# A change to a kernel

A Trainium2 kernel in raw Bass. Each change is traced through the code before it is run; then its result is given, and at the end why.

## The inputs

From the reference program:

~~~python
D_MODEL = 1024
BATCH = 1
SEQ = 256
DEPTH = 2
GRID_W = 64
CTX_LEN = 256
N_FOURIER_GROUPS = 4
FOURIER_GROUP_DIM = D_MODEL // 8
FOURIER_WIDTH = N_FOURIER_GROUPS * FOURIER_GROUP_DIM
N_SGU_HEADS = 4
SGU_HEAD_DIM = D_MODEL // 8
SGU_WIDTH = N_SGU_HEADS * SGU_HEAD_DIM
CHUNK = 128
EVEN_IN_WIDTH = FOURIER_WIDTH + 2 * SGU_WIDTH
EVEN_OUT_WIDTH = FOURIER_WIDTH + SGU_WIDTH
NA_HEADS = 16
NA_HEAD_DIM = D_MODEL // NA_HEADS
WIN_H = 8
WIN_W = 16
D_FF = 2816
CONV_W = 3
N_MOD = 6
EPS = 1e-6
NEG_INF = -1e30
N_EVEN = (DEPTH + 1) // 2
N_ODD = DEPTH // 2
DEPTH_2 = 1
HEAD_DIM = 64
DIL_GROUPS = ((128, 1), (512, 4), (2048, 16))
DIL_HEADS = 4
DIL_WIDTH = len(DIL_GROUPS) * DIL_HEADS * HEAD_DIM
DIL_OUT = DIL_HEADS * HEAD_DIM
SWA_Q_HEADS = 16
SWA_KV_HEADS = 2
SWA_REP = SWA_Q_HEADS // SWA_KV_HEADS
SWA_WINDOW = 128
SWA_Q_WIDTH = SWA_Q_HEADS * HEAD_DIM
SWA_KV_WIDTH = SWA_KV_HEADS * HEAD_DIM
N_ALIBI_HEADS = SWA_Q_HEADS + len(DIL_GROUPS) * DIL_HEADS
TOP_K = 4
def setup_inputs(seed=0):
    out = dict(first_inputs(seed))
    for name, value in second_inputs(seed + 1).items():
        if name != "x":
            out[name + "_2"] = value
    return out
def setup_inputs(seed=0):
    import zlib
    import numpy as np
    out = dict(_drawn_inputs(seed))
    spreads = {}
    factors = {'odd_q_g': 8.0,
     'odd_k_g': 6.639,
     'odd_rpb': 8.0,
     'ffn_conv_b': 4.31,
     'sinks_2': 4.992,
     'router_b_2': 2.901,
     'b_gate_2': 8.0,
     'b_up_2': 8.0,
     'b_down_2': 6.484,
     'ln2_b_2': 2.842}
    for name, (base, spread) in spreads.items():
        noise = np.random.default_rng([zlib.crc32(name.encode()), seed]).standard_normal(out[name].shape)
        drawn = base * np.exp(spread * noise) if base else spread * noise
        out[name] = __import__('jax').numpy.asarray(drawn.astype(out[name].dtype))
    for name, factor in factors.items():
        out[name] = (out[name] * factor).astype(out[name].dtype)
    return out
~~~

## The kernel

This version passes the check below. Parts that the changes do not touch are left out, as marked.

~~~python
from contextlib import ExitStack
import numpy as np
import concourse.bass as bass
from concourse import mybir
F32 = mybir.dt.float32
I32 = mybir.dt.int32
U32 = mybir.dt.uint32
ALU = mybir.AluOpType
ACT = mybir.ActivationFunctionType
AX = mybir.AxisListType.X
ADD, MULT, SUB, MAX, MIN = ALU.add, ALU.mult, ALU.subtract, ALU.max, ALU.min
P = 128
D = 1024
KC = D // P
L = 256
FF = 2816
FC = FF // P
NE = 32
CAP = 64
NOV = 4 * L // CAP
SLOT = 4096
NSLOT = 6
BIGNEG = -1.0e30
# ... lines 24 to 37 stand in the diff
    return np.exp2(-8.0 * h / 28).astype(np.float32)
class Line:
    def __init__(self, sem):
        self.sem, self.n, self.items = sem, 0, []
    def do(self, fn, *waits):
        self.n += 1
        self.items.append((list(flat(waits)), fn, self.sem, 1))
        return (self.sem, self.n)
    def go(self, fn, *waits):
        self.items.append((list(flat(waits)), fn, None, 0))
    def dma(self, fn, sem, count, *waits):
        self.items.append((list(flat(waits)), fn, sem, 16))
        return (sem, count)
    def now(self):
        return (self.sem, self.n)
def flat(waits):
    for w in waits:
# ... lines 55 to 60 left out
def emit(eng, items, seen):
    for item in items:
        waits, fn, sem, inc = item
        for s, v in flat(waits):
# ... lines 65 to 68 left out
        if sem is not None:
            ins.then_inc(sem, inc)
def build(nc, a, out):
    ctx = ExitStack()
    with ctx:
        def sb(name, shape, dt=F32):
            return ctx.enter_context(nc.sbuf_tensor(name, shape, dt))
        def sem(name):
            return ctx.enter_context(nc.semaphore(name))
        ps = [ctx.enter_context(nc.psum_tensor(f"ps{i}", [P, 512], F32)) for i in range(8)]
        ring = sb("ring", [P, NSLOT * SLOT])
        xT = sb("xT", [P, KC, 512])
        hT = sb("hT", [P, KC, 512])
        big = sb("big", [P, 12288])
        cols = sb("cols", [P, NCOLS])
        konst = sb("konst", [P, NK])
        bc = sb("bc", [P, NB])
        ones = sb("ones", [P, P])
        onesd = sb("onesd", [P, P])
# ... lines 88 to 96 stand in the diff
        s_x, s_c1, s_c2, s_c3 = sem("s_x"), sem("s_c1"), sem("s_c2"), sem("s_c3")
        s_late, s_out, s_fin, s_tail = sem("s_late"), sem("s_out"), sem("s_fin"), sem("s_tail")
        def col(name, i=0, n=1):
            return cols[:, COLS[name] + i:COLS[name] + i + n]
        ident = konst[:, 0:128]
        def view(base, off, *dims):
            n = int(np.prod(dims))
            v = base[:, off:off + n]
            if len(dims) == 2:
                return v.rearrange("p (a b) -> p a b", a=dims[0])
            if len(dims) == 3:
                return v.rearrange("p (a b c) -> p a b c", a=dims[0], b=dims[1])
            return v
        def tt(q, o, x, y, op, *w):
            return q.do(lambda e: e.tensor_tensor(o, x, y, op), *w)
        def ts(q, o, x, s1, v2, op0, op1, *w):
            if op1 is None:
                return q.do(lambda e: e.tensor_scalar(o, x, s1, None, op0), *w)
            return q.do(lambda e: e.tensor_scalar(o, x, s1, v2, op0, op1), *w)
        def stt(q, o, x, s, y, op0, op1, *w):
            return q.do(lambda e: e.scalar_tensor_tensor(o, x, s, y, op0, op1), *w)
        def cp(q, o, x, *w):
            if q is AC:
                return q.do(lambda e: e.copy(o, x), *w)
            return q.do(lambda e: e.tensor_copy(o, x), *w)
        def act(o, x, f, *w, bias=0.0, scale=1.0, acc=None):
            if acc is None:
                return AC.do(lambda e: e.activation(o, x, f, bias=bias, scale=scale), *w)
            return AC.do(lambda e: e.activation(o, x, f, bias=bias, scale=scale, accum_out=acc), *w)
        def red(o, x, op, *w):
            return DVE.do(lambda e: e.tensor_reduce(o, x, AX, op), *w)
        def recip(o, x, *w):
            return DVE.do(lambda e: e.reciprocal(o, x), *w)
        def fill(q, o, v):
            return q.do(lambda e: e.memset(o, v))
        def mm(o, pairs, *w, start=True, stop=True, check=False):
            n = len(pairs)
            for i, (l, r) in enumerate(pairs):
                def fn(e, l=l, r=r, i=i):
                    return e.matmul(o, l, r, start=start and i == 0, stop=stop and i == n - 1,
                                    skip_group_check=check)
                if i < n - 1:
                    PE.go(fn, *(w if i == 0 else ()))
                else:
                    t = PE.do(fn, *(w if i == 0 else ()))
            return t
        def tr(o, x, *w):
            k = x.shape[0]
            return PE.do(lambda e: e.transpose(o, x, ident[0:k, 0:k]), *w)
        class Banks:
            def __init__(self):
                self.i, self.free, self.held = 0, [[] for _ in range(8)], set()
            def take(self, hold=False):
                while self.i in self.held:
                    self.i = (self.i + 1) % 8
                b = self.i
                self.i = (b + 1) % 8
                if hold:
                    self.held.add(b)
                return b, ps[b], self.free[b]
            def drop(self, b, *tokens):
                self.held.discard(b)
                self.free[b] = list(tokens)
        banks = Banks()
# ... lines 161 to 169 stand in the diff
                    self.count[k] += 16
                    fn = src if callable(src) else (lambda e, s: e.dma_start(s[0], s[1]))
                    if callable(src):
                        t = SP.dma(lambda e, d=dst, f=src: f(e, d), s_slot[k], self.count[k], *self.free[k])
                    else:
                        t = SP.dma(lambda e, d=dst, s=src: e.dma_start(d, s), s_slot[k], self.count[k],
                                   *self.free[k])
                self.free[k] = []
# ... lines 178 to 183 stand in the diff
            return k, v[0], t
        t_x = AC.dma(lambda e: e.dma_start(xT[:, :, :], a["xT"].rearrange("p (k t) -> p k t", k=KC)), s_x, 16)
        t_cols = AC.dma(lambda e: e.dma_start(cols[:, :], a["cols"]), s_c1, 16)
        t_konst = AC.dma(lambda e: e.dma_start(konst[:, :], a["konst"]), s_c2, 16)
        t_bc = AC.dma(lambda e: e.dma_start(bc[:, :], a["rows"].to_broadcast([P, NB])), s_c3, 16)
        fill(PO, ones[:, :], 1.0)
# ... lines 190 to 217 stand in the diff
            for k in range(KC):
                sq = ptb[k % 2][:, 0:T]
                t = act(sq, xT[:, k, 0:T], ACT.Square, x_ready[k], sq_free[k % 2])
                tm = PE.do(lambda e, sq=sq, k=k: e.matmul(pt[:, 0:T], onesd[:, :], sq, start=k == 0,
                                                          stop=k == KC - 1), t, free, t_fill)
                sq_free[k % 2] = tm
            r = wk[2][:, 0:T]
            t = act(r, pt[:, 0:T], ACT.Sqrt, tm, wkf.get(2), bias=epsc[:, 0:1])
            banks.free[b] = [t]
            t = recip(r, r, t)
            got = []
            for k in range(KC):
# ... lines 230 to 238 stand in the diff
            return got
        sqf, wkf = {}, {}
# ... lines 241 to 251 stand in the diff
        vN = view(big, 4096, 4, 512)
        Bc = view(big, 6144, 16, 256)
        aT = view(big, 10240, 4, 512)
        k, wt, t = wtile(a["even_w_in"], 0, 512)
        t_f = []
        for c in range(4):
            b, pt, free = banks.take()
            tm = mm(pt[:, :], [(wt[:, kc, P * c:P * c + P], hT[:, kc, :]) for kc in range(KC)], t, h_ready, free)
            tv = cp(DVE, fT[:, c, :], pt[:, :], tm)
# ... lines 261 to 272 stand in the diff
            b, pt, free = banks.take()
            tm = mm(pt[:, :], [(wt[:, kc, P * c:P * c + P], hT[:, kc, :]) for kc in range(KC)], t, h_ready, free)
            ta = act(uT[:, c, :], pt[:, :], ACT.Gelu_apprx_tanh, tm)
            banks.free[b] = [ta]
            t_u.append(ta)
        wring.done(k, tm)
        k, wt, t = wtile(a["even_w_in"], 1024, 512)
        t_v = []
        for n in range(4):
            b, pt, free = banks.take()
            tm = mm(pt[:, :], [(hT[:, kc, P * n:P * n + P], wt[:, kc, :]) for kc in range(KC)], t, h_ready, free)
            ta = act(vN[:, n, :], pt[:, :], ACT.Gelu_apprx_tanh, tm)
# ... lines 285 to 287 left out
            tq = tt(DVE, sq, v3, v3, MULT, ta, wkf.get(n % 2))
            tq = red(sm[n][:, 0:4], sq, ADD, tq)
            wkf[n % 2] = tq
            tq = act(sm[n][:, 4:8], sm[n][:, 0:4], ACT.Sqrt, tq, t_fill, bias=epsc[:, 0:1], scale=1.0 / P)
            tq = recip(sm[n][:, 4:8], sm[n][:, 4:8], tq)
# ... lines 293 to 298 stand in the diff
                b, pt, free = banks.take()
                for i in range(2):
                    tm = mm(pt[:, 256 * i:256 * i + 256], [(fT[:, g, P * (n + i):P * (n + i) + P], dftc)],
                            t_f[g], t_dft, free)
                tv = cp(DVE, Bc[:, 4 * g + n:4 * g + n + 2, :], pt[:, :].rearrange("p (i c) -> p i c", i=2), tm)
# ... lines 304 to 306 left out
        for g in range(4):
# ... lines 308 to 314 left out
            ta = cp(AC, aT[:, g, :], pt[:, :], tm)
# ... lines 316 to 318 left out
        for g in range(4):
# ... lines 320 to 322 left out
            bs = bc[:, P * g:P * g + P].unsqueeze(1).to_broadcast([P, 4, P])
            s = wk[g % 2][:, 0:512]
            tv = tt(DVE, s.rearrange("p (n q) -> p n q", n=4), pt[:, :].rearrange("p (n q) -> p n q", n=4), bs, ADD,
                    tm, t_bc, wkf.get(g % 2))
            banks.free[b] = [tv]
            tv = tt(DVE, uT[:, g, :], uT[:, g, :], s, MULT, tv, t_u[g])
# ... lines 329 to 334 stand in the diff
                b, pt, free = banks.take()
                src = [aT[:, g, :] for g in range(4)] + [uT[:, g, :] for g in range(4)]
                tm = mm(pt[:, :], [(wt[:, kc, P * c:P * c + P], src[kc]) for kc in range(KC)], t, t_a, free)
# ... lines 338 to 344 stand in the diff
            down = a["ffn_w_down"][l].rearrange("(k p) n -> p k n", p=P)
            t_g, tmp_free = [], [wkf.get(0), wkf.get(1), wkf.get(2)]
            for i in range(FC // 2):
                k, (wg, wv), t = wring.load([(0, (KC, 256), up[:, :, 256 * i:256 * i + 256]),
                                             (2048, (KC, 256), up[:, :, FF + 256 * i:FF + 256 * i + 256])])
                for c in range(2):
                    j = 2 * i + c
                    bg, pg, fg = banks.take()
                    bv, pv, fv = banks.take()
                    tg = mm(pg[:, 0:T], [(wg[:, kc, P * c:P * c + P], hT[:, kc, 0:T]) for kc in range(KC)],
# ... lines 355 to 359 left out
                    ta = act(x, pg[:, 0:T], ACT.Identity, tg, tmp_free[j % 3], bias=col("cb", 22 * l + j), scale=w[1])
                    td = stt(DVE, x3[:, :, 1:L], p3[:, :, 0:L - 1], w[0], x3[:, :, 1:L], MULT, ADD, ta)
                    td = stt(DVE, x3[:, :, 0:L - 1], p3[:, :, 1:L], w[2], x3[:, :, 0:L - 1], MULT, ADD, td)
                    banks.free[bg] = [td]
                    ta = act(x, x, ACT.Silu, td)
                    td = tt(DVE, gT[:, j, :], x, pv[:, 0:T], MULT, ta, tv, big_free)
                    banks.free[bv] = [td]
# ... lines 367 to 372 stand in the diff
                bt = [banks.take() for _ in range(2)]
                for n in range(2):
                    k, (wt,), t = wring.load([(0, (11, 256), down[:, 11 * n:11 * n + 11, 256 * i:256 * i + 256])])
                    for c in range(2):
                        _, pt, free = bt[c]
                        tm = mm(pt[:, 0:T], [(wt[:, m, P * c:P * c + P], gT[:, 11 * n + m, :]) for m in range(11)],
                                t, t_g[11 * n:11 * n + 11], free, start=n == 0, stop=n == 1)
                        if n == 1:
# ... lines 381 to 390 stand in the diff
        vv = view(big, 6144, 4, D)
        def head_norm(dst, pt, tm, g, n):
            i = hn[0] % 2
            hn[0] += 1
# ... lines 395 to 438 left out
        t_hfree = tm
# ... lines 440 to 445 left out
        def softmax_rows(S, w, tS, mx_given=None):
# ... lines 447 to 522 left out
        t_hfree, t_last = ffn(1, L)
# ... lines 524 to 553 left out
        for at, w in ((0, 512), (512, 256)):
# ... lines 555 to 564 left out
        k, wt, t = wtile(w2, 3328, 256)
# ... lines 566 to 583 left out
        t_sg = [chunks(3584 + D * i, D, sg[i], lambda o, p, tm: act(o, p, ACT.Sigmoid, tm, t_hd)) for i in range(2)]
# ... lines 585 to 687 left out
        b, pt, free = banks.take()
        tm = mm(pt[:, 0:L], [(onesd[:, :], xs[kc]) for kc in range(KC)], x_ready, free)
# ... lines 690 to 692 left out
        for kc in range(KC):
# ... lines 694 to 699 left out
        banks.free[b] = [t_xc[-1]]
        r = wk[2][:, 0:L]
        t = act(r, p2[:, 0:L], ACT.Sqrt, tv, wkf.get(2), bias=epsc[:, 1:2])
        banks.free[b2] = [t]
        t = recip(r, r, t)
        t_y = []
        for kc in range(KC):
            t1 = tt(DVE, xs[kc], xs[kc], r, MULT, t, t_xc[kc])
            t_y.append(act(xs[kc], xs[kc], ACT.Identity, t1, bias=col("l1b", kc), scale=col("l1g", kc)))
        t_free = [AC.now(), DVE.now(), PE.now(), PO.now()]
        yN = view(big, 0, 2, D)
        bdn = big[0:NE, 2048:3072]
        l2g, l2b = big[:, 3072:4096], big[:, 4096:5120]
        rw = view(big, 5120, KC, NE)
        lg = view(big, 5376, 2, NE)
        oh = view(big, 5440, 2, 4, NE)
        gk = view(big, 5696, 2, 4, NE)
        Mt = view(big, 5952, 2, NE)
        G = view(big, 6016, 2, NE)
        pos = view(big, 6080, 2, NE)
# ... lines 720 to 741 stand in the diff
                b, pt, free = banks.take()
                for c in range(4):
                    tm = tr(pt[:, P * c:P * c + P], xs[4 * i + c][:, P * n:P * n + P], t_y, free)
                t = cp(AC, yN[:, n, 512 * i:512 * i + 512], pt[:, :], tm, t_free)
                banks.free[b] = [t]
                t_yN.append(t)
# ... lines 748 to 754 stand in the diff
        iota = konst[:, 384:448]
        for n in range(2):
            v8, i4, nm, ex, sm_, rc = (top[:, n, 0:8], top[:, n, 8:16], top[:, n, 16:17], top[:, n, 20:24],
                                       top[:, n, 24:25], top[:, n, 25:26])
            i8 = topi[:, 8 * n:8 * n + 8]
            t1 = DVE.do(lambda e, v8=v8, n=n: e.max(v8, lg[:, n, :]), t)
            t2 = DVE.do(lambda e, v8=v8, n=n, i8=i8: e.max_index(i8, v8, lg[:, n, :]), t1)
            t2 = cp(DVE, i4, i8, t2)
            t1 = ts(DVE, nm, v8[:, 0:1], -1.0, None, MULT, None, t1)
            t1 = act(ex, v8[:, 0:4], ACT.Exp, t1, bias=nm, acc=sm_)
            t1 = recip(rc, sm_, t1)
            t1 = ts(DVE, ex, ex, rc, None, MULT, None, t1)
# ... lines 767 to 771 left out
        t_G = [t4, t5]
        tri = konst[:, 128:256]
        b, pt, free = banks.take()
        mm(pt[:, 0:NE], [(tri, Mt[:, 0, :])], t_G, free)
        tm = mm(pt[:, NE:2 * NE], [(ones[:, :], Mt[:, 0, :]), (tri, Mt[:, 1, :])])
        t = stt(DVE, pos, pt[:, 0:64].rearrange("p (n e) -> p n e", n=2), 1.0, Mt, ADD, MULT, tm)
        banks.free[b] = [t]
        t_pos = ts(DVE, pos, pos, -1.0, None, ADD, None, t)
        b, pt, free = banks.take()
# ... lines 781 to 783 left out
        banks.free[b] = [t_GT]
        b, pt, free = banks.take()
# ... lines 786 to 788 left out
        tm = mm(pt[0:NE, 0:16], [(Mt[:, n, :], ov[:, 512:528]) for n in range(2)], t_G, t_n, free)
# ... lines 790 to 795 left out
        tm = mm(pt[0:NE, 64:80], [(tri[0:NE, 0:NE], ext)], t)
# ... lines 797 to 799 left out
        t1 = tt(DVE, le[:, 0:16], inc, konst[0:NE, 512:528], ALU.is_le, t)
        t1 = tt(DVE, le[:, 16:32], le[:, 0:16], ext, MULT, t1)
        mm(pt[:, 128:160], [(ones[0:NE, :], le)], t1)
        tm = mm(pt[:, 160:176], [(ones[0:NE, :], ext)])
        ovE, ovB = ov[:, 144:160], ov[:, 160:176]
        t = cp(DVE, ov[:, 144:192], pt[:, 128:176], tm)
# ... lines 806 to 937 stand in the diff
                q.items.append(("if", None, i, body))
        for n in range(2):
            for i in range(2):
                def fn(e, n=n, i=i):
                    return e.matmul(acc[n][i][:, :], GT[:, P * n:P * n + P], bdn[:, 512 * i:512 * i + 512],
                                    start=False, stop=True, skip_group_check=True)
# ... lines 944 to 967 left out
        SP.items.append(("wait", (s_out, 32)))
# ... lines 969 to 991 left out
def constants():
    f = np.float32
    kon = np.zeros((P, NK), f)
    kon[:, 0:128] = np.eye(P)
    i = np.arange(P)
    kon[:, 128:256] = i[:, None] < i[None, :]
    kon[:, 256:384] = (i[:, None] // 64 == i[None, :] // 64) / 64.0
    kon[:, 384:448] = np.arange(64)[None, :]
    qc, kc = i % 64, np.arange(64)
# ... lines 1001 to 1006 stand in the diff
    n = 1.0 / np.sqrt(float(L * P))
    dft = np.concatenate([np.cos(ang_c) * n, -np.sin(ang_c) * n], 1)
    fold = lambda m: m.reshape(2, P, L).transpose(1, 0, 2).reshape(P, 2 * L)
    dft = np.concatenate([dft, fold(np.cos(ang_l)), fold(np.sin(ang_l))], 1).astype(f)
# ... lines 1011 to 1016 left out
def kernel(**inputs):
# ... lines 1018 to 1020 left out
    x = {k: np.asarray(v) for k, v in inputs.items()}
    asc = np.ascontiguousarray
    def tocols(v):
        return v.reshape(-1, P).T
    cpair = np.stack([x["c"][0].reshape(KC, P), x["c_ctx"].reshape(KC, P)], 1)
# ... lines 1026 to 1032 stand in the diff
    z = x["odd_rpb"][0].reshape(16, -1)[:, win[:, None] + np.arange(ZW)[None, :]]
    arrays = {
        "xT": xt, "cols": np.concatenate(cols, 1),
        "rows": np.concatenate([x["even_b_s"].reshape(1, -1), x["router_b_2"], x["sinks_2"]], 1),
        "wsT": x["even_w_s"][0].transpose(2, 0, 1).reshape(P, -1),
        "zwin": z.transpose(1, 0, 2).reshape(2, P, -1),
        "ln2_2": np.concatenate([x["ln2_g_2"], x["ln2_b_2"]], 0),
# ... lines 1040 to 1049 stand in the diff
        feed[f"in_{n}_dram"] = v
        aps[n] = nc.dram_tensor(f"in_{n}_dram", v.shape, _mybir.dt.from_np(v.dtype), kind="ExternalInput").ap()
    o = nc.dram_tensor("out_0_dram", (L, D), _mybir.dt.float32, kind="ExternalOutput").ap()
    build(nc, aps, o)
    r = _run(nc, [feed], core_ids=[0])
    return r.results[0]["out_0_dram"].reshape(1, L, D)
~~~

## The check

Each version is built for the chip and then run in the instruction-level simulator with its race detector on. The run must end, and the outputs must be finite and agree with the reference within bounds. A version can fail by a data race, a semaphore race, a deadlock, NaN or inf, wrong values, a read of memory that it has not written, or a refusal by the build. The simulator fills memory that was never written with NaN and refuses most reads of bytes that still belong to an earlier tile.

## Change 1, to the kernel above

~~~diff
--- before.py
+++ after.py
@@ -24,14 +24,14 @@
 COLS = {}
 _n = 0
 for _name, _w in (("n1", 16), ("n2", 16), ("adab", 96), ("cw", 132), ("cb", 44), ("l1g", 8), ("l1b", 8),
-                  ("qg", 1), ("kg", 1), ("c", 16), ("bg", 256), ("bu", 256)):
+                  ("qg", 1), ("kg", 1), ("c", 16)):
     COLS[_name] = _n
     _n += _w
 NCOLS = _n
 BCOLS = {"bs": 0, "rb": 512, "sink": 544}
 NB = 560
-KONST = {"ident": 0, "tri": 128, "half": 256, "iota": 384, "mask": 448, "slot": 512}
-NK = 528
+KONST = {"ident": 0, "tri": 128, "half": 256, "iota": 384, "mask": 448, "slot": 512, "fold": 528, "part": 530}
+NK = 532
 ZW = 157
 def alibi():
     h = np.arange(1, 29, dtype=np.float32)
@@ -88,9 +88,10 @@
         epsc = sb("epsc", [P, 2])
         wk = [sb(f"wk{i}", [P, 776]) for i in range(3)]
         ptb = [sb(f"pt{i}", [P, 1536]) for i in range(2)]
-        s2 = sb("s2", [P, 16])
-        mod = sb("mod", [P, 96])
-        amul = sb("amul", [P, 32])
+        s2 = sb("s2", [P, KC, 32])
+        mods = [sb(f"mod{i}", [P, 96]) for i in range(2)]
+        amuls = [sb(f"amul{i}", [P, 32]) for i in range(2)]
+        part = [sb(f"part{i}", [P, 512]) for i in range(2)]
         sm = [sb(f"sm{i}", [P, 8]) for i in range(8)]
         PE, DVE, AC, PO, SP = (Line(sem(f"s_{n}")) for n in ("pe", "dve", "act", "pool", "sp"))
         s_slot = [sem(f"s_w{i}") for i in range(NSLOT)]
@@ -161,9 +162,12 @@
         class Ring:
             def __init__(self):
                 self.i, self.free, self.count = 0, [[] for _ in range(NSLOT)], [0] * NSLOT
+                self.live = set()
             def load(self, parts):
                 k = self.i % NSLOT
                 self.i += 1
+                assert k not in self.live
+                self.live.add(k)
                 base = k * SLOT
                 for off, dims, src in parts:
                     dst = view(ring, base + off, *dims)
@@ -178,6 +182,7 @@
                 return k, [view(ring, base + off, *dims) for off, dims, _ in parts], t
             def done(self, k, *tokens):
                 self.free[k] = list(tokens)
+                self.live.discard(k)
         wring = Ring()
         def wtile(w, c0, n):
             k, v, t = wring.load([(0, (KC, n), w.rearrange("(k p) n -> p k n", p=P)[:, :, c0:c0 + n])])
@@ -190,28 +195,48 @@
         fill(PO, onesd[:, :], 1.0 / D)
         fill(PO, epsc[:, 0:1], 1e-6)
         t_fill = fill(PO, epsc[:, 1:2], 1e-5)
-        t_s2 = act(s2[:, :], col("c", 0, 16), ACT.Silu, t_cols)
-        def modulation(l, *w):
-            b, pt, free = banks.take()
-            for i in range(12):
-                k, wt, t = wtile(a["ada_w"][l], 512 * i, 512)
-                for c in range(4):
-                    o = pt[:, 8 * i + 2 * c:8 * i + 2 * c + 2]
-                    tm = mm(o, [(wt[:, kc, P * c:P * c + P], s2[:, 2 * kc:2 * kc + 2]) for kc in range(KC)],
-                            t, t_s2, free)
-                wring.done(k, tm)
-            m3 = mod[:, :].rearrange("p (c v) -> p c v", v=2)
-            ab = col("adab", 48 * l, 48).unsqueeze(2).to_broadcast([P, 48, 2])
-            t = tt(DVE, m3, pt[:, 0:96].rearrange("p (c v) -> p c v", v=2), ab, ADD, tm, t_cols, *w)
-            banks.free[b] = [t]
-            for n, name in ((0, "n1"), (1, "n2")):
-                g = col(name, 8 * l, 8).unsqueeze(2).to_broadcast([P, 8, 2])
-                o = amul[:, 16 * n:16 * n + 16].rearrange("p (c v) -> p c v", v=2)
-                t2 = stt(DVE, o, m3[:, 24 * n + 8:24 * n + 16, :], 1.0, g, ADD, MULT, t)
-            return t2
-        def mcol(part, k, v):
-            i = 2 * (8 * part + k) + v
-            return mod[:, i:i + 1]
+        t_s2 = fill(PO, s2[:, :, :], 0.0)
+        t_s2 = act(s2[:, :, 0:2], col("c", 0, 16).rearrange("p (k v) -> p k v", v=2), ACT.Silu, t_cols, t_s2)
+        part_free = [None, None]
+        class Modulation:
+            def __init__(self, l):
+                self.l, self.mod, self.amul, self.at = l, mods[l], amuls[l], 0
+            def tiles(self, n):
+                first = self.at
+                bm_, pm, fm = banks.take(hold=True)
+                for i in range(first, first + n):
+                    k, wt, t = wtile(a["ada_w"][self.l], 512 * i, 512)
+                    b, pt, free = banks.take()
+                    for h in range(2):
+                        for g in range(4):
+                            def fn(e, h=h, g=g, pt=pt, wt=wt):
+                                return e.matmul(pt[32 * g:32 * g + 32, :], s2[:, 2 * g + h, :], wt[:, 2 * g + h, :],
+                                                start=h == 0, stop=h == 1, skip_group_check=True)
+                            tm = PE.do(fn, t, t_s2, free)
+                    wring.done(k, tm)
+                    z = part[i % 2]
+                    tz = cp(DVE if i % 2 else AC, z[:, :], pt[:, :], tm, part_free[i % 2])
+                    banks.free[b] = [tz]
+                    for c in range(4):
+                        o = pm[:, 8 * i + 2 * c:8 * i + 2 * c + 2]
+                        tm = mm(o, [(z[:, P * c:P * c + P], konst[:, 528:530])], tz, t_konst, fm)
+                    part_free[i % 2] = tm
+                self.at += n
+                c0, nc_ = 4 * first, 4 * n
+                m3 = self.mod[:, :].rearrange("p (c v) -> p c v", v=2)
+                ab = col("adab", 48 * self.l + c0, nc_).unsqueeze(2).to_broadcast([P, nc_, 2])
+                t = tt(DVE, m3[:, c0:c0 + nc_, :], pm[:, 2 * c0:2 * (c0 + nc_)].rearrange("p (c v) -> p c v", v=2),
+                       ab, ADD, tm, t_cols)
+                banks.drop(bm_, t)
+                for n_, name in ((0, "n1"), (1, "n2")):
+                    if first <= 6 * n_ + 3 < self.at:
+                        g = col(name, 8 * self.l, 8).unsqueeze(2).to_broadcast([P, 8, 2])
+                        o = self.amul[:, 16 * n_:16 * n_ + 16].rearrange("p (c v) -> p c v", v=2)
+                        t = stt(DVE, o, m3[:, 24 * n_ + 8:24 * n_ + 16, :], 1.0, g, ADD, MULT, t)
+                self.t = t
+            def col(self, part, k, v):
+                i = 2 * (8 * part + k) + v
+                return self.mod[:, i:i + 1]
         def norm_mod(n, which, T, out_done):
             sq_free = [sqf.get(i) for i in range(2)]
             b, pt, free = banks.take()
@@ -230,9 +255,9 @@
                 h = hT[:, k, 0:T]
                 t1 = tt(DVE, h, xT[:, k, 0:T], r, MULT, t, x_ready[k], out_done)
                 for s in range(T // L):
-                    A = amul[:, 16 * n + 2 * k + s:16 * n + 2 * k + s + 1]
+                    A = M.amul[:, 16 * n + 2 * k + s:16 * n + 2 * k + s + 1]
                     hs = hT[:, k, L * s:L * s + L]
-                    t2 = act(hs, hs, ACT.Identity, t1, t_mod, bias=mcol(which, k, s), scale=A)
+                    t2 = act(hs, hs, ACT.Identity, t1, M.t, bias=M.col(which, k, s), scale=A)
                 got.append(t2)
             wkf[2] = t1
             sqf[0], sqf[1] = sq_free
@@ -241,11 +266,12 @@
         def gated_add(pt, c, part, T, tm):
             for s in range(T // L):
                 x = xT[:, c, L * s:L * s + L]
-                t = stt(DVE, x, pt[:, L * s:L * s + L], mcol(part, c, s), x, MULT, ADD, tm)
+                t = stt(DVE, x, pt[:, L * s:L * s + L], M.col(part, c, s), x, MULT, ADD, tm, M.t)
             x_ready[c] = t
             return t
         x_ready = [t_x] * KC
-        t_mod = modulation(0)
+        M = Modulation(0)
+        M.tiles(4)
         h_ready = norm_mod(0, 0, 512, None)
         fT = view(big, 0, 4, 512)
         uT = view(big, 2048, 4, 512)
@@ -261,12 +287,6 @@
             banks.free[b] = [tv]
             t_f.append(tv)
         wring.done(k, tm)
-        kdft, vd, t_dft = wring.load([(0, (256 + 1024,), a["dft"])])
-        dftc = vd[0][:, 0:256]
-        cl = vd[0][:, 256:768].rearrange("p (k l) -> p k l", k=2)
-        sl = vd[0][:, 768:1280].rearrange("p (k l) -> p k l", k=2)
-        kws, vws, t_ws = wring.load([(0, (4, P), a["wsT"].rearrange("p (g q) -> p g q", g=4))])
-        wsT = vws[0]
         k, wt, t = wtile(a["even_w_in"], 512, 512)
         t_u = []
         for c in range(4):
@@ -293,6 +313,13 @@
             t_v.append(tt(DVE, v3, v3, sm[n][:, 4:8].unsqueeze(2).to_broadcast([P, 4, P]), MULT, tq))
         wring.done(k, tm)
         t_hfree = tm
+        M.tiles(4)
+        kdft, vd, t_dft = wring.load([(0, (256 + 1024,), a["dft"])])
+        dftc = vd[0][:, 0:256]
+        cl = vd[0][:, 256:768].rearrange("p (k l) -> p k l", k=2)
+        sl = vd[0][:, 768:1280].rearrange("p (k l) -> p k l", k=2)
+        kws, vws, t_ws = wring.load([(0, (4, P), a["wsT"].rearrange("p (g q) -> p g q", g=4))])
+        wsT = vws[0]
         t_b = {}
         for g in range(4):
             for n in range(0, 4, 2):
@@ -329,6 +356,7 @@
             wkf[g % 2] = tv
             t_a.append(tv)
         wring.done(kws, tm)
+        M.tiles(4)
         for i in range(2):
             k, wt, t = wtile(a["even_w_out"], 512 * i, 512)
             for c in range(4):
@@ -338,7 +366,7 @@
                 banks.free[b] = [gated_add(pt, 4 * i + c, 2, 512, tm)]
             wring.done(k, tm)
         big_free = [tm, AC.now(), DVE.now()]
-        def ffn(l, T):
+        def ffn(l, T, side=None):
             ns = T // L
             gT = view(big, 0, FC, T)
             up = a["ffn_w_up"][l].rearrange("(k p) n -> p k n", p=P)
@@ -367,6 +395,8 @@
                     tmp_free[j % 3] = td
                     t_g.append(td)
                 wring.done(k, tv)
+                if side:
+                    side(i)
             wkf.update(enumerate(tmp_free))
             t_hfree = tv
             for i in range(4):
@@ -381,10 +411,11 @@
                             banks.free[bt[c][0]] = [gated_add(pt, 2 * i + c, 5, T, tm)]
                     wring.done(k, tm)
             return t_hfree, tm
+        M1 = Modulation(1)
         h_ready = norm_mod(1, 3, 512, t_hfree)
-        t_hfree, t_last = ffn(0, 512)
+        t_hfree, t_last = ffn(0, 512, lambda i: M1.tiles(1) if i < 10 else M1.tiles(2))
         big_free = [t_last, DVE.now()]
-        t_mod = modulation(1, AC.now(), DVE.now())
+        M = M1
         h_ready = norm_mod(0, 0, 512, t_hfree)
         qT = view(big, 0, KC, L)
         kT = view(big, 2048, KC, 512)
@@ -720,22 +751,25 @@
         GT = big[0:NE, 6144:6400]
         top = view(big, 6400, 2, 40)
         ov = big[:, 6480:7040]
-        XT = [view(big, 7040 + 512 * i, KC, CAP) for i in range(2)]
-        HE = [view(big, 8064 + 512 * i, KC, CAP) for i in range(2)]
-        SgT = [big[0:CAP, 9088 + 256 * i:9344 + 256 * i] for i in range(2)]
-        Sx = [view(big, 9600 + 256 * i, 2, 2, CAP) for i in range(2)]
-        gu = [view(big, 10112 + 1024 * i, 4, 256) for i in range(2)]
-        ySB = [view(hT[0:CAP, 2 * i:2 * i + 2, :].rearrange("p a b -> p (a b)"), 0, 2, 512) for i in range(2)]
+        XT = [view(big, 7040 + 1024 * i, KC, P) for i in range(2)]
+        HT = [view(big, 9088 + 1024 * i, KC, P) for i in range(2)]
+        SgT = [big[:, 11136 + 256 * i:11392 + 256 * i] for i in range(2)]
+        hflat, xflat = (v[:, :, :].rearrange("p a b -> p (a b)") for v in (hT, xT))
+        gu = [view(hflat, 1536 * i, 3, 512) for i in range(2)]
+        Sx = [view(hflat, 3072 + 512 * i, 2, 2, P) for i in range(2)]
+        ySB = [view(xflat, 1024 * i, 2, 512) for i in range(2)]
+        bgr, bur = xflat[0:NE, 2048:3072], xflat[0:NE, 3072:4096]
         topi = sb("topi", [P, 16], U32)
         ovi = sb("ovi", [1, 32], I32)
         lsem = [0]
-        def late(dst, src):
+        def late(dst, src, *w):
             lsem[0] += 16
-            return AC.dma(lambda e: e.dma_start(dst, src), s_late, lsem[0], t_free)
+            return AC.dma(lambda e: e.dma_start(dst, src), s_late, lsem[0], t_free, *w)
         late(rw, a["router_w_2"].rearrange("(k p) n -> p k n", p=P))
         late(bdn, a["b_down_2"])
         late(l2g, a["ln2_2"][0:1, :].to_broadcast([P, D]))
-        t_late = late(l2b, a["ln2_2"][1:2, :].to_broadcast([P, D]))
+        late(l2b, a["ln2_2"][1:2, :].to_broadcast([P, D]))
+        t_late1 = (s_late, lsem[0])
         t_yN = []
         for n in range(2):
             for i in range(2):
@@ -748,7 +782,9 @@
         b, pt, free = banks.take()
         for n in range(2):
             tm = mm(pt[:, NE * n:NE * n + NE], [(xs[kc][:, P * n:P * n + P], rw[:, kc, :]) for kc in range(KC)],
-                    t_y, t_late, free)
+                    t_y, t_late1, free)
+        late(bgr, a["b_gate_2"], tm)
+        t_late = late(bur, a["b_up_2"], tm)
         rb = bc[:, BCOLS["rb"]:BCOLS["rb"] + NE].unsqueeze(1).to_broadcast([P, 2, NE])
         t = tt(DVE, lg, pt[:, 0:64].rearrange("p (n e) -> p n e", n=2), rb, ADD, tm, t_free)
         banks.free[b] = [t]
@@ -806,132 +842,157 @@
         banks.free[b] = [t]
         t = tt(DVE, ovB, konst[:, 512:528], ovB, SUB, t)
         t_ovB = ts(DVE, ovB, ovB, 1.0, float(CAP), ADD, MULT, t)
-        t_ovi = cp(DVE, ovi[0:1, 0:16], ovE[0:1, :], t_ovB)
+        t_ovi = ts(DVE, ovi[0:1, 0:16], ovE[0:1, :], float(NE - 1), None, MIN, None, t_ovB)
         t_ovi = cp(DVE, ovi[0:1, 16:17], ov[0:1, 176:177], t_ovi)
         acc = [[ps[2 * n + i] for i in range(2)] for n in range(2)]
-        guB, misc, yB = [ps[4], ps[5]], ps[6], ps[7]
-        f_gu, f_misc, f_y = [banks.free[4], banks.free[5]], banks.free[6], banks.free[7]
-        f_acc = [banks.free[i] for i in range(4)]
         wg, wu, wd = (a[n] for n in ("w_gate_2", "w_up_2", "w_down_2"))
-        f_XT, f_HE, f_SgT, f_Sx, f_gub, f_ySB = ([t_free, t_free] for _ in range(6))
+        f_ps = {i: list(banks.free[i]) for i in range(8)}
+        f_XT, f_SgT, f_Sx, f_gu, f_ySB, f_HT = ([t_free, t_free] for _ in range(6))
         started = [False]
-        state = {"misc": f_misc, "y": f_y}
+        Eb = [sb(f"Eb{i}", [NE, P])[:, :] for i in range(2)]
+        f_E = [None, None]
+        HALF = (slice(0, CAP), slice(CAP, 2 * CAP))
         def select(i, pc, gc, *w):
-            for n in range(2):
-                ts(DVE, Sx[i][:, 0, n, :], iota, pc[n], None, ALU.is_equal, None, *w, t_pos, f_Sx[i])
-                t = ts(DVE, Sx[i][:, 1, n, :], iota, pc[n], gc[n], ALU.is_equal, MULT, *w, t_G)
+            for z in range(2):
+                for n in range(2):
+                    ts(DVE, Sx[i][:, 0, n, HALF[z]], iota, pc[z][n], None, ALU.is_equal, None, *w, t_pos, f_Sx[i])
+                    t = ts(DVE, Sx[i][:, 1, n, HALF[z]], iota, pc[z][n], gc[z][n], ALU.is_equal, MULT, *w, t_G)
             return t
         def gather(i, t):
-            def part(hf, bank, free):
+            got = []
+            for hf in range(2):
+                pt = ps[6 + hf]
                 for c in range(4):
                     d = 4 * hf + c
-                    tm = mm(bank[:, CAP * c:CAP * c + CAP],
-                            [(yN[:, n, P * d:P * d + P], Sx[i][:, 0, n, :]) for n in range(2)], t, t_yN, free)
-                return tm
-            def out_of(hf, bank, tm):
-                return cp(AC, XT[i][:, 4 * hf:4 * hf + 4, :],
-                          bank[:, 0:256].rearrange("p (c s) -> p c s", c=4), tm, f_XT[i])
-            tm = part(0, yB, state["y"])
-            state["y"] = t0 = out_of(0, yB, tm)
+                    tm = mm(pt[:, P * c:P * c + P], [(yN[:, n, P * d:P * d + P], Sx[i][:, 0, n, :]) for n in range(2)],
+                            t, t_yN, f_ps[6 + hf])
+                ta = cp(AC if hf else DVE, XT[i][:, 4 * hf:4 * hf + 4, :], pt[:, :].rearrange("p (c s) -> p c s", c=4),
+                        tm, f_XT[i])
+                f_ps[6 + hf] = ta
+                got.append(ta)
+            return got
+        def turn_gates(i, t):
             for n in range(2):
-                tr(misc[0:CAP, 256 + P * n:256 + P * n + P], Sx[i][:, 1, n, :], t, state["misc"])
-            tm = part(1, misc, None)
-            ta = cp(AC, SgT[i], misc[0:CAP, 256:512], tm, f_SgT[i])
-            state["misc"] = t1 = out_of(1, misc, tm)
-            got = [ta, t0, t1]
+                tm = tr(ps[6][:, P * n:P * n + P], Sx[i][:, 1, n, :], t, f_ps[6])
             f_Sx[i] = tm
-            return got
-        def expert(i, src, bgc, buc, t_in, t_b, between):
-            x = XT[i]
-            for hf in range(2):
-                kg, (tg,), t_g = wring.load([(0, (KC, 512), src(wg, hf))])
-                ku, (tu,), t_u = wring.load([(0, (KC, 512), src(wu, hf))])
-                pt = guB[hf]
-                for c in range(4):
-                    mm(pt[:, CAP * c:CAP * c + CAP], [(tg[:, kc, P * c:P * c + P], x[:, kc, :]) for kc in range(KC)],
-                       t_g, t_in, f_gu[hf])
-                    tm = mm(pt[:, 256 + CAP * c:256 + CAP * c + CAP],
-                            [(tu[:, kc, P * c:P * c + P], x[:, kc, :]) for kc in range(KC)], t_u)
-                wring.done(kg, tm)
-                wring.done(ku, tm)
-                g1, u1, sg_, hb = (gu[hf][:, z, :] for z in range(4))
-                b4 = [v[:, 4 * hf:4 * hf + 4].unsqueeze(2).to_broadcast([P, 4, CAP]) for v in (bgc, buc)]
-                r4 = [v.rearrange("p (c s) -> p c s", c=4) for v in (g1, u1, pt[:, 0:256], pt[:, 256:512])]
-                t1 = tt(DVE, r4[0], r4[2], b4[0], ADD, tm, t_b, f_gub[hf])
-                t2 = tt(DVE, r4[1], r4[3], b4[1], ADD, tm)
-                f_gu[hf] = t2
-                t1 = ts(DVE, g1, g1, 7.0, None, MIN, None, t1)
-                ta = act(sg_, g1, ACT.Sigmoid, t1, scale=1.702)
-                t2 = ts(DVE, u1, u1, 7.0, -7.0, MIN, MAX, t2)
-                t2 = stt(DVE, u1, u1, 1.0, g1, ADD, MULT, t2)
-                t_h = tt(DVE, HE[i][:, 4 * hf:4 * hf + 4, :].rearrange("p c s -> p (c s)"), u1, sg_, MULT, t2, ta,
-                         f_HE[i])
-                f_gub[hf] = t_h
-                hs[hf] = t_h
-            f_XT[i] = tm
-            nxt = between() if between else None
-            for n, pt in enumerate((yB, guB[0])):
-                k, (wt,), t = wring.load([(0, (KC, 512), src(wd, n))])
-                f = state["y"] if n == 0 else f_gu[0]
-                for m in range(2):
-                    tm = mm(pt[0:CAP, :], [(HE[i][:, j, :], wt[:, j, :]) for j in range(4 * m, 4 * m + 4)],
-                            t, hs[m], f, start=m == 0, stop=m == 1)
-                wring.done(k, tm)
-                ta = cp(AC, ySB[i][:, n, :], pt[0:CAP, :], tm, f_ySB[i])
-                ty[n] = ta
-                if n == 0:
-                    state["y"] = ta
-                else:
-                    f_gu[0] = [f_gu[0], ta]
-            f_HE[i] = tm
+            f_ps[6] = ta = cp(AC, SgT[i], ps[6][:, 0:2 * P], tm, f_SgT[i])
+            return ta
+        def scatter(i, t_y, t_sg):
             for n in range(2):
                 for q in range(2):
-                    tm = mm(acc[q][n][:, :], [(SgT[i][:, P * q:P * q + P], ySB[i][:, n, :])], ty[n], f_acc[2 * q + n],
-                            start=not started[0], stop=False, check=True)
+                    tm = mm(acc[q][n][:, :], [(SgT[i][:, P * q:P * q + P], ySB[i][:, n, :])], t_y[n], t_sg,
+                            f_ps[2 * q + n], start=not started[0], stop=False, check=True)
             started[0] = True
             f_ySB[i] = f_SgT[i] = tm
-            return nxt
-        hs, ty = [None] * 2, [None] * 2
-        def prep(e):
-            i = e % 2
-            t = select(i, [pos[:, n, e:e + 1] for n in range(2)], [G[:, n, e:e + 1] for n in range(2)])
-            return gather(i, t)
-        t_in = prep(0)
-        for e in range(NE):
-            def src(w, hf, e=e):
-                return w[e].rearrange("(k p) n -> p k n", p=P)[:, :, 512 * hf:512 * hf + 512]
-            t_in = expert(e % 2, src, col("bg", 8 * e, 8), col("bu", 8 * e, 8), t_in, None,
-                          (lambda e=e: prep(e + 1)) if e + 1 < NE else None)
+        def both(bank, lhs, w, hf, free, *waits):
+            ld = [wring.load([(0, (KC, 512), w(z, hf))]) for z in range(2)]
+            for kc in range(KC):
+                for z in range(2):
+                    k, (wt,), t = ld[z]
+                    def fn(e, z=z, kc=kc, wt=wt):
+                        return e.matmul(bank[HALF[z], :], lhs[:, kc, HALF[z]], wt[:, kc, :], start=kc == 0,
+                                        stop=False, skip_group_check=True)
+                    ws = (t, free, *waits) if kc == 0 else ()
+                    if kc == KC - 1:
+                        wring.done(k, PE.do(fn))
+                    else:
+                        PE.go(fn, *ws)
+            return PE.now()
+        def pair(i, src, E, t_in, t_E, prev, nxt):
+            t_h = []
+            for hf in range(2):
+                pg, pu = ps[4 + 2 * hf], ps[5 + 2 * hf]
+                for pt, w, bias, fb in ((pg, wg, bgr, 4 + 2 * hf), (pu, wu, bur, 5 + 2 * hf)):
+                    both(pt, XT[i], src(w), hf, f_ps[fb], t_in)
+                    tm = mm(pt[:, :], [(E, bias[:, 512 * hf:512 * hf + 512])], t_E, t_late, start=False, check=True)
+                    if pt is pg:
+                        tg = tm
+                g, u, sig = (gu[hf][:, z, :] for z in range(3))
+                t1 = ts(DVE, g, pg[:, :], 7.0, None, MIN, None, tg, f_gu[hf])
+                f_ps[4 + 2 * hf] = t1
+                ta = act(sig, g, ACT.Sigmoid, t1, f_gu[hf], scale=1.702)
+                t2 = ts(DVE, u, pu[:, :], 7.0, -7.0, MIN, MAX, tm, f_gu[hf])
+                f_ps[5 + 2 * hf] = t2
+                t2 = stt(DVE, u, u, 1.0, g, ADD, MULT, t2)
+                t_h.append(tt(DVE, u, u, sig, MULT, t2, ta))
+            f_XT[i] = tm
+            t_ht = []
+            def turn(hf):
+                pt = ps[4 + hf]
+                for c in range(4):
+                    tm = tr(pt[:, P * c:P * c + P], gu[hf][:, 1, P * c:P * c + P], t_h[hf], f_ps[4 + hf])
+                f_gu[hf] = tm
+                ta = cp(AC, HT[i][:, 4 * hf:4 * hf + 4, :], pt[:, :].rearrange("p (c s) -> p c s", c=4), tm, f_HT[i])
+                f_ps[4 + hf] = ta
+                t_ht.append(ta)
+            turn(0)
+            if prev:
+                scatter(*prev)
+            t_sel = nxt[1]() if nxt else None
+            got = gather(nxt[0], t_sel) if nxt else None
+            turn(1)
+            t_y = []
+            for n in range(2):
+                tm = both(ps[4 + n], HT[i], src(wd), n, f_ps[4 + n], t_ht)
+                ta = cp(AC if n else DVE, ySB[i][:, n, :], ps[4 + n][:, :], tm, f_ySB[i])
+                f_ps[4 + n] = ta
+                t_y.append(ta)
+                if n == 0 and nxt:
+                    sg_next = turn_gates(nxt[0], t_sel)
+            f_HT[i] = tm
+            return t_y, (got, sg_next) if nxt else None
+        def chosen(p):
+            es = (2 * p, 2 * p + 1)
+            return select(p % 2, [[pos[:, n, e:e + 1] for n in range(2)] for e in es],
+                          [[G[:, n, e:e + 1] for n in range(2)] for e in es])
+        t = chosen(0)
+        ready, prev = (gather(0, t), turn_gates(0, t)), None
+        for p in range(NE // 2):
+            def src(w, p=p):
+                return lambda z, hf: w[2 * p + z].rearrange("(k p) n -> p k n", p=P)[:, :, 512 * hf:512 * hf + 512]
+            E = Eb[p % 2]
+            t_E = cp(PO, E.rearrange("e (z s) -> e z s", z=2),
+                     ident[0:NE, 2 * p:2 * p + 2].unsqueeze(2).to_broadcast([NE, 2, CAP]), t_konst, f_E[p % 2])
+            nxt = ((p + 1) % 2, lambda p=p: chosen(p + 1)) if p + 1 < NE // 2 else None
+            sg_now = ready[1]
+            t_y, ready = pair(p % 2, src, E, ready[0], t_E, prev, nxt)
+            f_E[p % 2] = f_XT[p % 2]
+            prev = (p % 2, t_y, sg_now)
+        scatter(*prev)
         lines = (PE, DVE, AC, SP)
         oneh, selb = ov[:, 192:224], ov[:, 224:256]
-        psel = [ov[:, 256 + n:257 + n] for n in range(2)]
-        gsel = [ov[:, 260 + n:261 + n] for n in range(2)]
-        bsel = [ov[:, 264 + 8 * n:272 + 8 * n] for n in range(2)]
-        scr = gu[0].rearrange("p a b -> p (a b)")[:, 0:256].rearrange("p (j e) -> p j e", j=8)
-        for i in range(NOV):
+        psel = [[ov[:, 256 + 2 * z + n:257 + 2 * z + n] for n in range(2)] for z in range(2)]
+        gsel = [[ov[:, 260 + 2 * z + n:261 + 2 * z + n] for n in range(2)] for z in range(2)]
+        Eo = ov[0:NE, 264:264 + 2 * CAP]
+        for i in range(0, NOV, 2):
             outer = [q.items for q in lines]
             for q in lines:
                 q.items = []
-            t1 = ts(DVE, oneh, iota[:, 0:NE], ovE[:, i:i + 1], None, ALU.is_equal, None, t_ovB, DVE.now())
-            for n in range(2):
-                t2 = tt(DVE, selb, oneh, pos[:, n, :], MULT, t1)
-                t2 = red(psel[n], selb, ADD, t2)
-                t2 = ts(DVE, psel[n], psel[n], ovB[:, i:i + 1], None, SUB, None, t2)
-                t1 = tt(DVE, selb, oneh, G[:, n, :], MULT, t2)
-                t1 = red(gsel[n], selb, ADD, t1)
-            for n, name in enumerate(("bg", "bu")):
-                bv_ = col(name, 0, 256).rearrange("p (e j) -> p j e", j=8)
-                t1 = tt(DVE, scr, bv_, oneh.unsqueeze(1).to_broadcast([P, 8, NE]), MULT, t1)
-                t1 = red(bsel[n], scr, ADD, t1)
-            t = select(i % 2, psel, gsel, t1)
-            t_in = gather(i % 2, t)
-            def src(w, hf, i=i):
-                def fn(e, dst):
-                    x = e.value_load(ovi[0:1, i:i + 1], min_val=0, max_val=NE - 1)
-                    return e.dma_start(dst, w[bass.ds(x, 1), :, 512 * hf:512 * hf + 512]
-                                       .rearrange("o (k p) n -> p (o k) n", p=P))
-                return fn
-            expert(i % 2, src, bsel[0], bsel[1], t_in, t1, None)
+            t1 = [t_ovB, DVE.now(), PE.now()]
+            for z in range(2):
+                j = i + z
+                t1 = ts(DVE, oneh, iota[:, 0:NE], ovE[:, j:j + 1], None, ALU.is_equal, None, t1)
+                for n in range(2):
+                    t2 = tt(DVE, selb, oneh, pos[:, n, :], MULT, t1)
+                    t2 = red(psel[z][n], selb, ADD, t2)
+                    t2 = ts(DVE, psel[z][n], psel[z][n], ovB[:, j:j + 1], None, SUB, None, t2)
+                    t1 = tt(DVE, selb, oneh, G[:, n, :], MULT, t2)
+                    t1 = red(gsel[z][n], selb, ADD, t1)
+                t1 = ts(DVE, Eo[:, HALF[z]], ovE[0:NE, j:j + 1].to_broadcast([NE, CAP]), konst[0:NE, 530:531], None,
+                        ALU.is_equal, None, t1)
+            b = i // 2 % 2
+            t = select(b, psel, gsel, t1)
+            def src(w, i=i):
+                def part(z, hf):
+                    def fn(e, dst):
+                        x = e.value_load(ovi[0:1, i + z:i + z + 1], min_val=0, max_val=NE - 1)
+                        return e.dma_start(dst, w[bass.ds(x, 1), :, 512 * hf:512 * hf + 512]
+                                           .rearrange("o (k p) n -> p (o k) n", p=P))
+                    return fn
+                return part
+            ready = (gather(b, t), turn_gates(b, t))
+            t_y, _ = pair(b, src, Eo, ready[0], t1, None, None)
+            scatter(b, t_y, ready[1])
             for q, items in zip(lines, outer):
                 body, q.items = q.items, items
                 q.items.append(("wait", t_ovi))
@@ -1001,6 +1062,8 @@
     start = np.clip(qc - 8, 0, 48)
     kon[:, 448:512] = np.where((kc >= start[:, None]) & (kc < start[:, None] + 16), 0.0, BIGNEG)
     kon[:, 512:528] = np.arange(16)[None, :]
+    kon[:, 528:530] = i[:, None] % 32 == np.arange(2)[None, :]
+    kon[:, 530] = i
     l, c = np.arange(L), np.arange(P)
     ang_c = 2 * np.pi * (np.outer(c, c) % P) / P
     ang_l = 2 * np.pi * (np.outer(l, l) % L) / L
@@ -1026,7 +1089,7 @@
     cols = [tocols(x["norm1_g"]), tocols(x["norm2_g"]), tocols(x["ada_b"]), tocols(x["ffn_conv_w"]),
             tocols(x["ffn_conv_b"]), tocols(x["ln1_g_2"]), tocols(x["ln1_b_2"]),
             np.tile(x["odd_q_g"][0], 2)[:, None], np.tile(x["odd_k_g"][0], 2)[:, None],
-            cpair.reshape(-1, P).T, tocols(x["b_gate_2"]), tocols(x["b_up_2"])]
+            cpair.reshape(-1, P).T]
     xt = np.concatenate([x["x"][0], x["ctx"][0]], 0).T.reshape(KC, P, 512).transpose(1, 0, 2).reshape(P, -1)
     q = np.arange(L)
     win = 232 - 31 * (q // 64) - q % 64
@@ -1040,10 +1103,10 @@
         "ada_w": x["ada_w"], "ffn_w_up": x["ffn_w_up"], "ffn_w_down": x["ffn_w_down"],
     }
     for n in ("even_w_in", "even_w_out", "odd_w_qkv", "odd_w_o", "w_in_2", "w_proj_a_2", "w_proj_b_2", "w_out_2",
-              "router_w_2", "w_gate_2", "w_up_2", "w_down_2", "b_down_2"):
+              "router_w_2", "w_gate_2", "w_up_2", "w_down_2", "b_gate_2", "b_up_2", "b_down_2"):
         arrays[n] = x[n][0]
     arrays.update(constants())
-    nc = _bacc.Bacc("TRN2", target_bir_lowering=False, num_devices=1)
+    nc = _bacc.Bacc("TRN2", target_bir_lowering=False, num_devices=1, dynamic_dma_scratch_size=1024)
     feed, aps = {}, {}
     for n, v in arrays.items():
         v = asc(v)
~~~

### Trace

1. Hunks, in order.
- `COLS` loses `bg`, `bu` (−512 columns); `konst` gains columns 528..531.
- SBUF: `s2` becomes [P, 8, 32]; `mods`, `amuls` double; `part0/1` [P, 512] are new.
- `Ring.live` with an assert.
- `Modulation.tiles`: column-tiled matmuls, a copy to `part`, fold matmuls into held bank `pm`.
- `norm_mod`, `gated_add` read `M`, wait `M.t`.
- `dft`, `wsT` loads move after the second `M.tiles(4)`.
- `ffn` gains `side`; `M1` is computed inside `ffn(0)`.
- MoE views move; `gu`, `Sx` go on `hT`; `ySB`, `bgr`, `bur` on `xT`.
- `late`: `t_late1`, two more DMAs on `s_late`.
- `ovi` written with MIN; `select`, `gather`, `turn_gates`, `scatter`, `both`, `pair` on banks 0..7; `Eb` on Pool.
- Overflow loop in pairs; host constants, inputs, `dynamic_dma_scratch_size=1024`.

2. Space per partition: −2048 (`cols`) +16 (`konst`) +960 (`s2`) +384 +128 +4096 (`part`) +1024 (`Eb`) = +4560 B. The scratch is set to 1024, against the 16 KiB that the Trainium skill's "SBUF — State Buffer" gives as the carve-out. The printed DMAs issue from `AC` and `SP`. The growth fits.

3. Modulation values. Group g writes `pt[32g:32g+32]` with `start=h == 0`; groups lie in different quadrants, so no start clears another's bits. Row 32g+v holds the sum over k = 2g, 2g+1; rows with v ≥ 2 are zero through `fill(PO, s2, 0.0)`. The fold column v selects `i % 32 == v` and sums four groups. Output columns `8*i+2*c` match the old layout. `konst` column 531 is host zero.

4. Are `amul` and `mod` ready in time? The condition is `first <= 6*n_+3 < self.at`. `amul` 0 needs chunks 8..15 (tiles 2, 3): first call, 0 ≤ 3 < 4. `amul` 1 needs chunks 32..39 (tiles 8, 9): third call, 8 ≤ 9 < 12. For `M1`: written at i = 3 and i = 9; tiles total 10 + 2 = 12. The `stt` waits `t`, a later DVE count than the earlier `mod` writes. Gate part 2 (tiles 4, 5) precedes `gated_add`. This closes.

5. Bank `pm` is held, dropped with `t`. `part_free[i % 2]` guards the rewrite of `z`. In `side(i)`, `banks.free[bg]` and `[bv]` are set before `side` runs. Ring: `dft`, `wsT` are loaded after tiles 4..7 and `wring.done(kws, tm)` precedes the third call; the release of `kdft` is in lines left out. `both` holds two slots and releases both.

6. `s_late`. Before the change all four DMAs were met by one wait, `t_late` = 64. Now `t_late1 = (s_late, 64)` is waited by the router matmuls. Can `bgr`/`bur` increments help to reach 64? Both are `late(..., tm)`, with `tm` the last router matmul, which follows the PE wait on 64. They issue only after 64 is passed; the next wait is 96, the full count. No other increments can meet 64. An old `t_late` wait further on now reads 96.

7. `bgr`, `bur` overwrite `xflat[0:32, 2048:4096]`, which are `xT` chunks 4..7 if `xs` lives there; the definition of `xs` is left out. Readers of `xs`: the transposes and router matmuls on PE, all at counts ≤ `tm`. Writers `t_y` on AC: `tm` waited them. `ySB` on `xflat[0:2048]` is written after a far later `tm`. `gu`, `Sx` on `hT` wait `t_free`. Ordered.

8. Prologue: `gather(0)` fills banks 6, 7, waiting `f_ps`; copies are DVE on 6 and AC on 7. `turn_gates` waits `f_ps[6]`, the DVE copy, and AC then reads bank 6 behind `tm`. No two engines meet on a bank.

9. `both`: at kc = 0 each z waits `t, free, waits`. At kc = 7, `PE.do(fn)` raises the count twice; `PE.now()` names z = 1. `start` on partitions 0..63 and 64..127 touches disjoint quadrants. The bias matmul `start=False` adds over all 128 partitions; `E` is [32, 128], `bias` [32, 512], both from partition 0. Down matmuls never carry `stop=True`, yet banks 4, 5 are then read; the Trainium skill's "PSUM — Partial Sum Buffer" states that the last flag has no effect and that a synchronised read inside a group is allowed. The builder's treatment is not printed.

10. `pair`, p = 0. hf 0 uses banks 4, 5; hf 1 uses 6, 7, waiting `f_ps[6]` (the `SgT` copy) and `f_ps[7]`. `g`, `sig`, `u` writes wait `f_gu[hf]`, the transposes of `u`, which waited `t_h`, itself behind the sigmoid read of `g`. The `stt` reads `g` from `t1` while waiting only `t2`: `t2` is a later count of the same semaphore, so `t1` is covered. `turn(0)` writes bank 4 after `f_ps[4]` = t1; `turn(1)` writes bank 5 after `f_ps[5]` = t2. `gather(1)` waits banks 6, 7 on hf 1's t1, t2.

11. `Sx[i]` rewrite: `select` for p+1 waits `f_Sx[i]` on the first `ts` only; the second `ts` writes `Sx[i][:, 1]`, which `turn_gates` read. It sits behind the first on the DVE queue, whose wait blocks both. `f_Sx[0]` is the prologue transposes when `chosen(2)` runs at p = 1. `gather` waits `t`, the last DVE count. Closed.

12. `SgT` and `ySB`. At p = 1, `scatter(0, …)` precedes `turn_gates(0)` for pair 2, so `f_SgT[0]` is already the scatter. At p = 2, `ySB[0]` waits that scatter too. At p = 15, `nxt` is None and the return parses as `(t_y, None)`; `scatter(*prev)` ends with `sg_now` from p = 14. `HT[i]` waits `f_HT[i]`; `XT[i]` waits `f_XT[i]`. `Eb` rewrite waits `f_E`, the last bias matmul. The first scatter uses `start=True` on each of banks 0..3 and waits `f_ps[0..3]`. Empty slots give zero gates and finite rows.

13. Possible cycle: at p, DVE runs `select` (waits PE earlier), the `XT` copy (waits `gather`), then the `ySB` copy. PE's `gather` needs only earlier DVE items. SP loads wait on `done` tokens six loads back, all earlier items. AC's `late` waits `tm`, which needs `t_y` and the four DMAs issued before. No cycle.

14. Overflow blocks. Each of `PE, DVE, AC, SP` gets a body; Pool has none, and `Eo` is written on DVE. `t1` includes `PE.now()`, guarding the `Eo` rewrite. `Eo` is `ov[0:32, 264:392]`, inside `ov`'s 560 columns and clear of 512:528. `ovE` on `[0:NE]` against column 530 gives the one-hot. For an odd count, z = 1 has `ovE` = 32: `oneh` is zero, gates are zero, MIN 31 keeps `value_load` in range. The condition on `i` and the handling of skipped counts are in lines left out; the step of 2 keeps `("if", None, i, body)` meaningful if it tests count > i. `ts` writes I32 from fp32 with MIN; the Trainium skill does not say this is refused. With `router_b_2` scaled, some blocks probably run: `value_load` now runs 12 times per block instead of 6, a register pressure whose limit is not printed.

15. Final bias matmul writes `acc[n][i]` with token half n, column half i, matching `acc[q][n]` in `scatter`.

16. Weighing: no printed access lacks a wait, the semaphore counts are exact, the values follow. The riskiest new accesses are the `s_late` wait at 64, closed by `late(bgr, a["b_gate_2"], tm)`, and the `xT` overwrite closed by the same token. Remaining doubt lies with the builder: unstopped groups, the I32 output, registers in the overflow body. The forecast is a pass.

Verdict before the run: it passes the check (chance of passing: 62 in 100).

### Result

The version passed the check.

## Why change 1 passed

A near version failed with a data race:

~~~text
RaceCondition: Single-core race (core 0)
WRITE(ring) without proper synchronization with prior op WRITE(ring) that updates s_w5 to 16, but this WRITE only waited on s_w5 >= 0. Both are SDMA packets (numbered per (queue, engine) ring, over the whole run, in the order their producers registered them): prior is packets on HWDGE queue of SP (qSPDynamicHW) engines 0,1,2,3,4,5,6,7,8,9,10,11,12,13,14,15 (#5 on engine 0); current is packets on HWDGE queue of SP (qSPDynamicHW) engines 0,1,2,3,4,5,6,7,8,9,10,11,12,13,14,15 (#11 on engine 0): same ring (engine 0), but no packet from #5 up to (not including) #11 carries DMB or WB, and a bit on t [cut]
[cut]
~~~

From that version to this one:

~~~diff
--- before.py
+++ after.py
@@ -163,7 +163,10 @@
             def __init__(self):
                 self.i, self.free, self.count = 0, [[] for _ in range(NSLOT)], [0] * NSLOT
+                self.live = set()
             def load(self, parts):
                 k = self.i % NSLOT
                 self.i += 1
+                assert k not in self.live
+                self.live.add(k)
                 base = k * SLOT
                 for off, dims, src in parts:
@@ -180,4 +183,5 @@
             def done(self, k, *tokens):
                 self.free[k] = list(tokens)
+                self.live.discard(k)
         wring = Ring()
         def wtile(w, c0, n):
@@ -284,10 +288,4 @@
             t_f.append(tv)
         wring.done(k, tm)
-        kdft, vd, t_dft = wring.load([(0, (256 + 1024,), a["dft"])])
-        dftc = vd[0][:, 0:256]
-        cl = vd[0][:, 256:768].rearrange("p (k l) -> p k l", k=2)
-        sl = vd[0][:, 768:1280].rearrange("p (k l) -> p k l", k=2)
-        kws, vws, t_ws = wring.load([(0, (4, P), a["wsT"].rearrange("p (g q) -> p g q", g=4))])
-        wsT = vws[0]
         k, wt, t = wtile(a["even_w_in"], 512, 512)
         t_u = []
@@ -317,4 +315,10 @@
         t_hfree = tm
         M.tiles(4)
+        kdft, vd, t_dft = wring.load([(0, (256 + 1024,), a["dft"])])
+        dftc = vd[0][:, 0:256]
+        cl = vd[0][:, 256:768].rearrange("p (k l) -> p k l", k=2)
+        sl = vd[0][:, 768:1280].rearrange("p (k l) -> p k l", k=2)
+        kws, vws, t_ws = wring.load([(0, (4, P), a["wsT"].rearrange("p (g q) -> p g q", g=4))])
+        wsT = vws[0]
         t_b = {}
         for g in range(4):
~~~

The weak place is the six-slot weight ring. `Ring.load` takes slot `self.i % NSLOT` and waits only on `self.free[k]`, which each load empties and only `done` refills. The deciding rule comes from this code: a slot's `done` must be traced before the sixth load after it.

In the near version, counting from 0, loads 0..3 are `M.tiles(4)`, load 4 is `even_w_in`, load 5 is `dft` (slot 5), and load 6 is `wsT` (slot 0). Loads 7 and 8 are `even_w_in`, and the second `M.tiles(4)` issues loads 9..12. Load 11 lands on slot 5 before `dftc` is read, with no wait. The printed message names `ring`, not the two loads, but the write that takes `s_w5` to 16 is the first load into slot 5, and #5 and #11 match the count, so the pair is `dft` and an `ada_w` tile. Load 12 would hit `wsT` the same way (not run). The Trainium skill's "DMA: Bandwidth & Descriptors" agrees with the message: one queue does not order two DMAs' writes.

Here `dft` and `wsT` follow that `M.tiles(4)` as loads 11 and 12 (slots 5, 0). The third `M.tiles(4)` takes slots 1..4, and slots 5 and 0 return at the `even_w_out` loads 17 and 18. `wring.done(kws, tm)` precedes them. The release of `kdft` is not printed, but `assert k not in self.live` held at build. Before the change, all twelve modulation loads preceded `dft`.

The trace in hindsight. Step 5 held the deciding fact, that `dft` and `wsT` load after tiles 4..7, but it counted no slots and did not use the `live` assert to close the unprinted `kdft` release. Step 16 ranked the `s_late` wait riskiest, while the near version broke on the ring. Steps 5, 7 and 14 rested on left-out lines: the `kdft` release, the home of `xs`, the overflow condition and `ovE` = 32. The pass settles, for the builder and simulator, the down matmuls without `stop=True` and the I32 output of MIN, and for the builder the 12 `value_load` calls per block. It does not show which overflow blocks executed, and the chip was not run.

To carry over. When new loads are inserted into a hand-managed ring of buffer slots, number every load modulo the slot count and check that each long-lived buffer is released before its slot comes round again.
